# A change to a kernel

A Trainium2 kernel in raw Bass. Each change is traced through the code before it is run; then its result is given, and at the end why.

## The inputs

From the reference program:

~~~python
D_MODEL = 1024
BATCH = 1
SEQ = 1024
DEPTH = 2
GRID_W = 64
CTX_LEN = 256
N_EVEN = (DEPTH + 1) // 2
N_ODD = DEPTH // 2
EPS = 1e-6
ROPE_BASE = 10000.0
BLOCK = 128
F_GROUPS = 4
F_GROUP_DIM = 128
F_WIDTH = F_GROUPS * F_GROUP_DIM
MLA_HEADS = 8
MLA_NOPE = 64
MLA_ROPE = 32
MLA_V = 64
MLA_Q_RANK = 384
MLA_KV_RANK = 256
MLA_WIDTH = MLA_HEADS * MLA_V
MLA_SCALE = 1.0 / math.sqrt(MLA_NOPE + MLA_ROPE)
EVEN_SPLITS = (F_WIDTH, F_WIDTH, MLA_Q_RANK, MLA_KV_RANK, MLA_ROPE, MLA_WIDTH)
EVEN_IN = sum(EVEN_SPLITS)
KV_COL0 = 2 * F_WIDTH + MLA_Q_RANK
KV_COL1 = KV_COL0 + MLA_KV_RANK + MLA_ROPE
EVEN_OUT = F_WIDTH + MLA_WIDTH
GQA_HEADS = 16
GQA_KV_HEADS = 4
GQA_GROUP = GQA_HEADS // GQA_KV_HEADS
GQA_HEAD_DIM = 64
WINDOW = 128
GQA_Q = GQA_HEADS * GQA_HEAD_DIM
GQA_KV = GQA_KV_HEADS * GQA_HEAD_DIM
GQA_WIDTH = GQA_Q
GQA_SCALE = 1.0 / math.sqrt(GQA_HEAD_DIM)
ODD_SPLITS = (GQA_Q, GQA_KV, GQA_KV, GQA_WIDTH)
ODD_IN = sum(ODD_SPLITS)
N_EVEN_2 = (DEPTH + 1) // 2
def setup_inputs(seed=0):
    out = dict(first_inputs(seed))
    for name, value in second_inputs(seed + 1).items():
        if name != "x":
            out[name + "_2"] = value
    return out
def setup_inputs(seed=0):
    import zlib
    import numpy as np
    out = dict(_drawn_inputs(seed))
    spreads = {}
    factors = {'norm_g': 7.305,
     'e_q_norm': 8.0,
     'e_kv_norm': 8.0,
     'o_sink': 8.0,
     'lru_b_a_2': 64.0,
     'lru_b_x_2': 49.539}
    for name, (base, spread) in spreads.items():
        noise = np.random.default_rng([zlib.crc32(name.encode()), seed]).standard_normal(out[name].shape)
        drawn = base * np.exp(spread * noise) if base else spread * noise
        out[name] = __import__('jax').numpy.asarray(drawn.astype(out[name].dtype))
    for name, factor in factors.items():
        out[name] = (out[name] * factor).astype(out[name].dtype)
    return out
~~~

## The kernel

This version passes the check below. Parts that the changes do not touch are left out, as marked.

~~~python
from contextlib import ExitStack
import math
import numpy as np
import concourse.bass as bass
from concourse import mybir
F32 = mybir.dt.float32
F32R = mybir.dt.float32r
BF16 = mybir.dt.bfloat16
U32 = mybir.dt.uint32
ALU = mybir.AluOpType
ACT = mybir.ActivationFunctionType
AX_X = mybir.AxisListType.X
P = 128
D = 1024
KT = D // P
S = 1024
CTX = 256
NL, NCT = S // P, CTX // P
NT = NL + NCT
COLS = S + CTX
# ... lines 21 to 23 left out
MH, M_NOPE, M_ROPE, M_V = 8, 64, 32, 64
M_QK = M_NOPE + M_ROPE
M_QR, M_KVR = 384, 256
M_SCALE = 1.0 / math.sqrt(M_QK)
# ... lines 28 to 41 left out
WS = 3
# ... lines 43 to 48 left out
NCB = 266
CS_WIN, CS_STRICT, NCS = 0, 256, 384
TAB = 1024
def shape_constants():
    f = np.float32
    i = np.arange(P)
    base, stage = np.zeros((P, NCB), f), np.zeros((P, NCS), f)
# ... lines 56 to 77 left out
    mla = np.zeros((P, 2, NT, M_ROPE), f)
# ... lines 79 to 101 left out
class Signalled:
    def __init__(self, own, ins):
        self.own, self.ins, self.sem = own, ins, None
    def then_inc(self, sem, n):
        self.ins.then_inc(sem, n)
        self.own.count[sem.name] = self.own.count.get(sem.name, 0) + n
        self.sem, self.at = sem, self.own.count[sem.name]
        return self
class InOrder:
    def __init__(self, eng, step):
        self.eng, self.step, self.last, self.count = eng, step, None, {}
    def op(self, issue):
        def call(*args, **kwargs):
            if self.last is not None:
                if self.last.sem is None:
                    self.last.then_inc(self.step, 1)
# ... lines 118 to 121 left out
def build(nc, A, out):
    with ExitStack() as ctx:
# ... lines 124 to 128 left out
        with ExitStack() as twins:
            HT_R, MIXT_R, W_R, WORK_R = [
# ... lines 131 to 140 left out
        MOD = sb("MOD", [P, 2, 24, 2])
        ASC = sb("ASC", [P, 2, KT, 2])
# ... lines 143 to 149 left out
        NEG_MAX, SINK_E, RECIP = SMX[:, 0:16], SM[:, 24:40], SM[:, 40:56]
        SUMS = [SMX[:, 16:32], SMX[:, 32:48]]
# ... lines 152 to 171 left out
        HTR = HT_R[:, :].rearrange("p (k c) -> p k c", k=KT)
# ... lines 173 to 179 left out
        w_in = [sem(f"w_in{i}") for i in range(WS)]
# ... lines 181 to 184 left out
        kvt_high, kvb_high, kt_high, q_high, k_high, k_low = [
            sem(n) for n in ("kvt_high", "kvb_high", "kt_high", "q_high", "k_high", "k_low")]
        kvb_v_low = sem("kvb_v_low")
        k_rope_high, k_rope_low, k_rope_all = [sem(f"k_rope_{n}") for n in ("high", "low", "all")]
# ... lines 189 to 202 left out
        s_ready = sem("s_ready")
        p_ready = sem("p_ready")
# ... lines 205 to 255 left out
        def view(eng, key):
            u, _, _, place = units[key]
# ... lines 258 to 262 left out
        def pe_read(eng, key):
            eng.wait_ge(unit_ready, units[key][0] + 1)
        def landed(eng, *keys):
            for key in keys:
                _, b, n, _ = units[key]
                eng.wait_ge(ev[b], n)
# ... lines 269 to 281 left out
        for name, c0 in (("f_gate", 512), ("f_in", 0), ("m_gate", 1696)):
# ... lines 283 to 296 left out
        for name, c0, n in [("g_kv", 1024, 2), ("g_gate", 1536, 4), ("g_q", 0, 4)]:
# ... lines 298 to 302 left out
        for name, c0 in (("r_gate", 1024), ("s_gate", 3072)):
            for m in range(2):
                add(f"{name}{m}", rows_by_tile(r_in, c0 + 256 * m, c0 + 256 * m + 256))
        for name, c0 in (("r_qk", 0), ("r_v", 512), ("s_q", 1536), ("s_k", 2048), ("s_v", 2560)):
# ... lines 307 to 310 left out
        for name, c0 in (("l_x", 2048), ("l_gate", 2560), ("h_gate", 1536), ("h_f", 512), ("h_i", 1024), ("h_q", 0)):
# ... lines 312 to 317 left out
        chunk_at = {name: n for n, (name, _) in enumerate(chunks)}
        def slot_view(n):
            _, src = chunks[n]
            k, w = src.shape[1], src.shape[2]
            return W[:, n % WS, 0:k * w].rearrange("p (k n) -> p k n", k=k)
        def weights(eng, name):
            n = chunk_at[name]
            loads = sum(src is not None for _, src in chunks[n % WS:n + 1:WS])
            eng.wait_ge(w_in[n % WS], 16 * loads)
# ... lines 327 to 381 left out
        O_HIGH = WORK_R[:, 9728:17920].rearrange("p (k c) -> p k c", k=KT)
# ... lines 383 to 398 left out
        def h_cuts(b, i):
            c = slice(i * P, (i + 1) * P)
            t = i - NCT
            if b == 1:
                high = MIXT_R[:, :, c] if i < NCT else O_HIGH[:, :, t * P:(t + 1) * P]
                return [(slice(0, KT), high)]
            if t >= 4:
                high = WORK_R[:, second_high[b]:second_high[b] + 4096].rearrange("p (k c) -> p k c", k=KT)
                return [(slice(0, KT), high[:, :, (t - 4) * P:(t - 3) * P])]
            cc = slice((t % 2) * P, (t % 2 + 1) * P)
            return [(slice(0, 4), MIXT_R[:, t // 2::2, cc]), (slice(4, KT), HTR[:, t // 2::2, cc])]
# ... lines 410 to 415 left out
        h_early = {1: list(range(NCT)), 2: list(range(NCT, NCT + 4)), 3: list(range(NCT, NCT + 4))}
# ... lines 417 to 421 left out
        TG = [(0, 256), (256, 768), (768, 1280)]
        TGL = TG[1:]
        mod_after = dict(zip((3, 5, 7, 9), first_mods))
        late_mods = [(0, 4), (0, 5)] + [(1, m) for m in range(6)]
        late_mod_after = {("f_gate", u): n for n, u in enumerate((3, 5, 8, 10))}
        late_mod_after.update({("f_in", u): 4 + n for n, u in enumerate((1, 3, 5, 8))})
        LATE_MOD = MIXT[:, 4:8, :].rearrange("p k c -> p (k c)")[:, 0:WSLOT].rearrange("p (k n) -> p k n", k=KT)
        def tiles_of(c0, c1):
            return range(c0 // P, c1 // P)
        class Att:
# ... lines 432 to 438 stand in the diff
        mla = Att("mla", [(t, h) for _, t, h, _ in mla_jobs], 0, 1536, 2, 1)
        last_of = {m: j for j, (m, _, _, _) in enumerate(mla_jobs)}
        first_of = {m: j for j, (m, _, _, _) in reversed(list(enumerate(mla_jobs)))}
        half_jobs = first_of[NT]
# ... lines 443 to 458 stand in the diff
        mla_before = [("q", 0), ("qt", 0), ("q", 1), ("qt", 1)]
        for step in list(mla_prep):
            mla_prep[step] = [e for e in mla_prep[step] if e not in mla_before]
        def job_width(j):
            _, t, _, quad = mla_jobs[j]
            return 4 * CTX if quad else COLS
        gqa = Att("gqa", [(t, h) for t in range(NL) for h in range(GH)], len(mla.jobs), 1024, 2, 1)
        def n_keys(att, t):
            if att is mla:
                return CTX if t < NCT else COLS
            return CTX + P * (min(t + 2, NL) - max(t - 1, 0))
        def score_at(att, j):
            o = att.bank0 * 512 + (j % att.bufs) * att.wide
            return PS[:, o:o + att.wide]
# ... lines 473 to 480 left out
        mla.P = [work(3840, 1280), work(5120, 1280)]
        assert chunk_at["mla_held"] - WS == chunk_at["kvb"] and chunk_at["kt_held"] - WS == chunk_at["kvat_held"]
        MLA_SLOT = W[:, chunk_at["mla_held"] % WS, :]
        mla.PT = [work(6400, 1280), MLA_SLOT[:, 0:1280]]
        mla.RX = [MLA_SLOT[:, 1280 + 256 * n:1536 + 256 * n] for n in range(2)]
        neg_of = lambda j: (NEG_MAX[:, 8 + 4 * (mla_jobs[j][1] % 2):12 + 4 * (mla_jobs[j][1] % 2)] if mla_jobs[j][3]
                            else NEG_MAX[:, mla_jobs[j][2]:mla_jobs[j][2] + 1])
        sums_of = lambda j: SUMS[mla_jobs[j][1] % 2][:, 8:12] if mla_jobs[j][3] else SUMS[mla_jobs[j][1] % 2][:, mla_jobs[j][2]:mla_jobs[j][2] + 1]
        gqa.P = [HTv[:, 2 * n:2 * n + 2, 512:1152] for n in range(2)]
        gqa.PT = [HTv[:, 4 + 2 * n:6 + 2 * n, 512:1152] for n in range(2)]
# ... lines 491 to 505 left out
        KVA = W[:, chunk_at["kvat_held"] % WS, :]
        KVAT = W_R[:, chunk_at["kvat_held"] % WS, 0:2560].rearrange("p (k c) -> p k c", k=2)
# ... lines 508 to 514 left out
        KVB_HIGH = W_R[:, chunk_at["kvb"] % WS, 2048:4096].rearrange("p (k s c) -> p k s c", k=2, s=2)
        KVB_LOW = E_HIGH[:, 4:6, 0:512]
        KVB_V_LOW = W_R[:, chunk_at["kvb"] % WS, 0:2048].rearrange("p (k h s c) -> p k h s c", k=2, h=MH, s=2)
        K_HIGH = [WORK_R[:, 15360:16640], WORK_R[:, 16640:17920], W_R[:, chunk_at["qb"] % WS, 2304:3584],
                  W_R[:, chunk_at["kt_held"] % WS, 2560:3840]]
        QAN = [work(3840, 384), work(4224, 384)]
        TMP1 = work(17920, 256)
# ... lines 522 to 527 stand in the diff
        Z = [FS[:, 0], U[:, :, 0, :], U[:, :, 5, :], U[:, :, 2, :], U[:, :, 3, :], U[:, :, 1, :], U[:, :, 7, :], FS[:, 1]]
        ZC = [work(17408, 512).rearrange("p (g c) -> p g c", g=F_G), UT[:, :, P:CTX]]
        FP = [work(16384, 1024).rearrange("p (g r c) -> p g r c", g=F_G, r=2), U[:, :, 4::2, :]]
        KT2 = work(0, 5120).rearrange("p (h c) -> p h c", h=GKV)
        VG = work(5120, 2560).rearrange("p (t n) -> p t n", t=NT)
        KN2 = [work(7680, 512), work(8192, 512)]
        QN2 = [work(8704 + 256 * n, 256) for n in range(4)]
        QT2 = [MIXT[:, :, 0:CTX], HTv[:, :, 0:CTX]] + [
            W[:, g_held, 2048 * n:2048 * (n + 1)].rearrange("p (t c) -> p t c", t=NL) for n in range(2)]
        TMP2 = work(17920, 256)
        SUMT = [work(8192, GH), work(8208, GH)]
# ... lines 539 to 558 left out
        for a in range(SH // 2):
            front, back = stick_chain(a)
            if a:
                front = [u for pair in zip(front[:3], tail) for u in pair] + front[3:]
# ... lines 563 to 565 left out
        decays = [n for n, (_, _, kb) in enumerate(blocks) if kb]
        def cols_of(n):
            _, g, kb = blocks[n]
# ... lines 569 to 585 left out
        HDN, HQN = len(HD), len(HQK)
# ... lines 587 to 591 left out
        NS = LEVELS + 2
# ... lines 593 to 597 left out
        def _(pe):
# ... lines 599 to 709 left out
            def boundary(b, name, first=None, behind=None):
                tiles = [i for bb, i in bounds if bb == b]
                for n, i in enumerate(tiles):
                    pe.wait_ge(mix_low, split_at[b, i] + 1)
                    for half in range(2):
                        bank = open_unit(pe, ("y", b, i, half), "dve" if b < 3 else "act")
                        c = slice(i * P, (i + 1) * P)
                        for k in range(KT):
                            if n == 0:
                                slab_split(f"{name}{half}", k)
                            high, low = HTR[:, k, c], MIXT_R[:, k, c]
# ... lines 721 to 821 left out
            for a in range(MH // 2):
                for c0, c1 in TG:
                    bank = open_unit(pe, ("kt", a, c0), "act" if a == 2 else "dve")
                    fs = slice(a * P, (a + 1) * P)
                    kvb_products(bank[:, 0:c1 - c0], (lambda k: KVB_HIGH[:, k, 0, fs], lambda k: KVB_LOW[:, k, fs]),
                                 (lambda k: KVAT[:, k, c0:c1], lambda k: KVAT_LOW[:, k, c0:c1]))
            def mla_vm(t):
                bank = open_unit(pe, ("vm", t), "act" if t % 2 else "dve")
                ts = slice(t * P, (t + 1) * P)
                kvb_products(bank.rearrange("p (h c) -> p h c", h=MH), (lambda k: KVAT[:, k, ts], lambda k: KVAT_LOW[:, k, ts]),
                             (lambda k: KVB_HIGH[:, k, 1, :].rearrange("p (h c) -> p h c", h=MH), lambda k: KVB_V_LOW[:, k, :, 1, :]))
            def mla_q(m):
                hh, t = mla_groups[m]
                project_n(("qn", m), t, weights(pe, "qb"), 384 * hh, 384 * hh + 384, "dve", k_rows=3, src=QAT)
# ... lines 836 to 839 left out
            def mla_qt(m):
                landed(pe, ("qn", m))
                transposes(("qt", m), [QN[:, h * M_QK:(h + 1) * M_QK] for h in range(4)], "dve", m=M_QK)
            def mla_prepare(steps):
                for what, m in steps:
                    (mla_q if what == "q" else mla_qt)(m)
            pe.wait_ge(dve_to_pe, 3)
            mla_prepare(mla_before[:1])
            pe.wait_ge(kvb_v_low, 1)
            for t in range(NT):
                mla_vm(t)
                if t in (2, 5):
                    mla_prepare(mla_before[1:3] if t == 2 else mla_before[3:])
# ... lines 853 to 855 left out
            def mla_scores(j):
                m, t, h, quad = mla_jobs[j]
                hh, i = divmod(h, 4)
                if i == 0:
                    landed(pe, ("qt", m))
                if m in (0, NCT) and i == 0:
                    for a in range(2):
                        for c0, _ in TG[:1] if m == 0 else TGL:
                            landed(pe, ("kt", a, c0))
                if m == NT:
                    pe.wait_ge(k_low, i + 1)
                if j >= mla.bufs:
                    pe.wait_ge(p_ready, mla.base + j - mla.bufs + 1)
# ... lines 869 to 875 stand in the diff
                        mm(sc[:, o:o + n], q[0], high[:, c:c + n], start=True, stop=False)
                    for o, c, n in at:
                        mm(sc[:, o:o + n], q[0], low[:, c:c + n], start=False, stop=False)
# ... lines 879 to 896 stand in the diff
                            else:
                                head, w = h - 1 + i, mla.PT[(jj - 1 + i) % 2][:, q * P:(q + 1) * P]
# ... lines 899 to 908 stand in the diff
                m = mla_jobs[jj][0]
                if jj == last_of[m]:
                    pe.wait_ge(recip_ready, m + 1)
                    transposes(("rt", "mla", m), [mla.RX[m % 2][:, r * P:(r + 1) * P] for r in range(2)], "dve")
            for t in range(NT):
                landed(pe, ("vm", t))
            pe.wait_ge(k_rope_all, 10)
# ... lines 916 to 930 stand in the diff
            for m in range(2 * NT):
                landed(pe, ("rt", "mla", m))
            pe.wait_ge(unit_ready, len(by_index))
            end_chunk("mla_held")
            pe.sem_inc(layer_done, 1)
# ... lines 936 to 947 left out
            for n in range(4):
                for g, (c0, _) in enumerate(TGL):
# ... lines 950 to 1001 left out
            def gqa_transposes(p):
                t, _ = pairs[p]
# ... lines 1004 to 1258 left out
        def _(act):
# ... lines 1260 to 1264 left out
            def from_dve():
                got[0] += 1
                act.wait_ge(to_act, got[0])
# ... lines 1268 to 1298 left out
            def x_evict(b, i):
                c = slice(i * P, (i + 1) * P)
                bank = take(act, ("xt", b, i, 0), "act")
                if b == 0:
                    f(HTv[:, 0:4, c], heads4(bank), ACT.Copy).then_inc(ev["act"], 1)
                    return
                for q in range(4):
                    if b < 2:
                        j = 0 if i >= NCT else 1
                        ins = f(HTv[:, q, c], bank[:, q * P:(q + 1) * P], ACT.Identity,
                                scale=ASC[:, b, q, j:j + 1], bias=MOD[:, b, q, j:j + 1])
# ... lines 1310 to 1313 left out
            def y_rows(b, i):
                n = bound_at[b, i]
                for half in range(2):
                    bank = take(act, ("y", b, i, half), "act")
                    f(JUNK_OF[b][:, 0:512], bank, ACT.Square, accum_out=SM[:, 4 + half:5 + half])
                    f(YB[n % 2][:, half * 512:(half + 1) * 512], bank, ACT.Copy).then_inc(ev["act"], 1)
                from_dve()
                give(f(SM[:, 7:8], SM[:, 6:7], ACT.Sqrt, scale=1.0 / D, bias=EPSC[:, :]))
            def split_high(name, slab=None):
                high, was = split[name]
                if was is not None:
                    act.wait_ge(w_used, chunk_at[was] + 1)
                w = weights(act, name)
                m = slab_step[name]
                for k in range(0, KT, m):
                    if slab is None or slab == k:
                        f(high[:, k:k + m, :], w[:, k:k + m, :], ACT.Copy).then_inc(w_high, 1)
            def h_split_high(b, i):
                landed(act, ("xt", b, i, 0), ("xt", b, i, 1))
                for ks, high in h_cuts(b, i):
                    f(high, HTv[:, ks, i * P:(i + 1) * P], ACT.Copy).then_inc(h_high, 1)
            def high_parts(i):
                c = slice(i * P, (i + 1) * P)
                f(HTR[:, :, c], MIXT[:, :, c], ACT.Copy).then_inc(mix_high, 1)
# ... lines 1338 to 1391 left out
            def copy_unit(key, dst, n, rows=P):
                bank = take(act, key, "act")
                f(dst, bank[0:rows, 0:n] if len(dst.shape) == 2 else bank[0:rows, 0:n].rearrange("p (h c) -> p h c", h=dst.shape[1]),
                  ACT.Copy).then_inc(ev["act"], 1)
            boundary(0)
            def lower_half(g):
                c0, c1 = TG[g]
                for q in range(4):
                    f(HTv[:, q, c0:c1], HTv[:, q, c0:c1], ACT.Identity,
                      scale=ASC[:, 0, q, g == 0:(g == 0) + 1], bias=MOD[:, 0, q, g == 0:(g == 0) + 1])
                f(E_HIGH[:, 0:4, c0:c1], HTv[:, 0:4, c0:c1], ACT.Copy).then_inc(lower_high, 1)
            def upper_half(g):
                c0, c1 = TG[g]
                act.wait_ge(upper_scaled, g + 1)
                f(E_HIGH[:, 4:KT, c0:c1], HTv[:, 4:KT, c0:c1], ACT.Copy).then_inc(upper_high, 1)
# ... lines 1407 to 1415 left out
            for u, name in enumerate(e_halves):
                what, n = divmod(u, 2)
                for g, (c0, c1) in enumerate(TG):
                    if g == 1 and u + 1 < len(e_halves):
                        split_high(e_halves[u + 1])
                    for r in range(2):
# ... lines 1422 to 1427 left out
                        f(MIXT[:, 2 * what + q, c0:c1], bank[:, 0:c1 - c0], ACT.Silu).then_inc(ev["act"], 1)
            for n, (tag, ka) in enumerate([("l", k) for k in range(NL)] + [("c", k) for k in range(NCT)]):
                if n >= 2:
                    t0, k0 = ([("l", k) for k in range(NL)] + [("c", k) for k in range(NCT)])[n - 2]
                    pe_read(act, ("fo", t0, k0))
                for gp in range(2):
                    bank = take(act, ("fp", tag, ka, gp), "act")
                    f(FP[n % 2][:, 2 * gp:2 * gp + 2, :, :], bank.rearrange("p (g r c) -> p g r c", g=2, r=2), ACT.Copy).then_inc(ev["act"], 1)
                if 1 <= n <= 4:
                    split_high("q_a", 2 * (n - 1))
            def row_rms(key, cols, n, m):
                bank = view(act, key)
                link(f(JUNK1[m], bank[:, 0:cols], ACT.Square, accum_out=SM[:, 40 + n % 2:41 + n % 2]))
                give(f(SM[:, 42 + n % 2:43 + n % 2], SM[:, 40 + n % 2:41 + n % 2], ACT.Sqrt, scale=1.0 / cols, bias=EPSC[:, :]))
            for n in range(NT + 1):
                if n < NT:
                    row_rms(("qa", n), M_QR, n, 0)
                if n:
                    t = n - 1
                    copy_unit(("qat", t), QAT[:, :, t * P:(t + 1) * P], 384)
                if 4 <= n < 8:
                    split_high("kv_a", 2 * (n - 4))
            for n in range(NT + 1):
                if n < NT:
                    row_rms(("kva", n), M_KVR, n, 1)
                if n:
                    t = n - 1
                    c = slice(t * P, (t + 1) * P)
                    bank = view(act, ("kvt", t))
                    f(KPT[64:96, c], bank[64:96, 256:384], ACT.Copy)
                    f(KVAT[:, :, c], bank[:, 0:256].rearrange("p (k c) -> p k c", k=2), ACT.Copy).then_inc(kvt_high, 1)
                if n == 4:
                    w = weights(act, "kvb")
                    for k in range(2):
                        f(KVB_HIGH[:, k].rearrange("p s (h c) -> p s h c", h=MH), w[:, k, :].rearrange("p (h s c) -> p s h c", h=MH, s=2),
                          ACT.Copy, scale=VC[:, VA["kv_norm"] + k:VA["kv_norm"] + k + 1]).then_inc(kvb_high, 1)
            f(K_HIGH[0][64:96, :], KPT[64:96, :], ACT.Copy).then_inc(k_rope_high, 1)
            for a in range(3):
                for c0, c1 in TG:
                    bank = view(act, ("kt", a, c0))
                    for r in range(2):
                        dst = KT1[0:64, 2 * a + r, c0:c1] if a == 2 else K_HIGH[2 * a + r][0:64, c0:c1]
                        ins = f(dst, bank[64 * r:64 * r + 64, 0:c1 - c0], ACT.Copy)
                    ins.then_inc(ev["act"] if a == 2 else kt_high, 1)
# ... lines 1472 to 1485 stand in the diff
                if t in (2, 5):
# ... lines 1487 to 1514 stand in the diff
            h_split_high(1, late[1])
            act.wait_ge(stream_out, 2)
            for n in range(NT):
                copy_unit(("gv", n), VG[:, n, :], 256)
                copy_unit(("gkt", n), KT2[:, :, n * P:(n + 1) * P], 512)
# ... lines 1520 to 1531 left out
            for n in range(4):
                for m in range(NL // 2):
                    copy_unit(("gqt", m, n), QT2[n][:, 2 * m:2 * m + 2, :], 512)
                    if m == 1 and n < 2:
                        split_high(f"g_q{n + 2}")
            def gqa_weigh(p):
                t, a = pairs[p]
                from_dve()
                if p >= 2:
                    pe_read(act, ("pt", "gqa", p - 2, pair_units(p - 2) - 1))
                main, tail = pair_at(p)
                for i in range(2):
                    h = 2 * a + i
                    if has_tail(p):
                        f(gqa.P[p % 2][:, i, 512:640], tail[:, i, :], ACT.Exp, bias=NEG_MAX[:, h:h + 1], scale=G_SCALE,
                          accum_out=SUMT[t % 2][:, h:h + 1])
                    f(gqa.P[p % 2][:, i, 0:512], main[:, i, :], ACT.Exp, bias=NEG_MAX[:, h:h + 1], scale=G_SCALE,
                      accum_out=SUMS[t % 2][:, h:h + 1]).then_inc(pair_weighed, 1)
            for p in range(len(pairs) + 2):
                if 1 <= p <= len(pairs):
                    if p >= 3:
                        pe_read(act, ("pv", "gqa", p - 3))
                    copy_unit(("pt", "gqa", p - 1, 0), gqa.PT[(p - 1) % 2][:, 0, 0:512], 512)
                if p < len(pairs):
                    gqa_weigh(p)
                if p < len(pairs) and pairs[p][1] == GH // 2 - 1:
                    act.wait_ge(sink_ready, pairs[p][0] + 1)
                    f(SINK_E, SINK_E, ACT.Exp).then_inc(sink_exp, 1)
# ... lines 1560 to 1600 left out
            for name, dst, scale in (("s_q", SQT, S_SCALE), ("s_k", SKT, 1.0)):
                split_high("s_k" if name == "s_q" else "s_v")
                for c0, c1 in TGL:
                    for q in (1, 3):
                        bank = take(act, (name, q, c0), "act")
                        f(dst[:, q, c0 - CTX:c1 - CTX], bank, ACT.Copy, scale=scale).then_inc(ev["act"], 1)
# ... lines 1607 to 1610 left out
            def stick_weights(n):
# ... lines 1612 to 1615 left out
                f(SPT[n % 2][:, :, 0:w], z_at(n)[:, :, 0:w], ACT.Exp).then_inc(weight_ready, 1)
            def stick_decay(n):
                if n in decays:
# ... lines 1619 to 1622 left out
                    f(SF[k % 2][:, 0:w], PS[:, 512:512 + w], ACT.Exp, scale=-1.0).then_inc(decay_out, 1)
            for n in range(len(blocks) + 2):
# ... lines 1625 to 1630 left out
                if n < len(blocks):
                    f(e, e, ACT.Ln, bias=1.0).then_inc(ln_ready, 1)
# ... lines 1633 to 1650 left out
            def lru_gates(ct):
                if ct >= 2:
                    act.wait_ge(lru_done, ct - 1)
                for gate in range(2):
                    b0 = VB["b_a" if gate == 0 else "b_x"] + ct
                    for half in range(2):
                        bank = take(act, ("lg", ct, gate, half), "act")
                        dst = LR[ct % 2][:, half * 512:half * 512 + 512] if gate == 0 else LX[:, ct, half * 512:half * 512 + 512]
                        f(dst, bank, ACT.Sigmoid, bias=VC[:, b0:b0 + 1]).then_inc(ev["act"], 1)
# ... lines 1660 to 1675 left out
            def by_tiles(name, dst, q, g, c0):
                bank = take(act, (name, q, c0), "act")
                f(dst[:, 4 * g:4 * g + 4, q, :], bank.rearrange("p (t c) -> p t c", t=4), ACT.Copy).then_inc(ev["act"], 1)
# ... lines 1679 to 1707 left out
            for t in range(NL + 1):
                for s in range(NS):
                    n = t * NS + s
                    if t < NL:
                        act.wait_ge(diff_ready, n + 1)
                        f(HD[n % HDN], HD[n % HDN], ACT.Exp).then_inc(decay_ready, 1)
# ... lines 1714 to 1732 left out
        def _(dve):
# ... lines 1734 to 1795 left out
            def split_low(name, slab=None):
                w = weights(dve, name)
                m = slab_step[name]
                for n in range(KT // m):
                    if slab is not None and slab != n:
                        continue
                    ks = slice(m * n, m * n + m)
                    dve.wait_ge(w_high, slabs_before[name] + n + 1)
                    v.tensor_tensor(low_of(name)[:, ks, :], w[:, ks, :], high_of(name)[:, ks, :], ALU.subtract).then_inc(w_low, 1)
            def h_split_low(b, i):
                c = slice(i * P, (i + 1) * P)
                for n, (ks, high) in enumerate(h_cuts(b, i)):
                    dve.wait_ge(h_high, h_before[b, i] + n + 1)
                    v.tensor_tensor(HTR[:, ks, c], HTv[:, ks, c], high, ALU.subtract).then_inc(h_low, 1)
# ... lines 1810 to 1834 left out
            def low_parts(b, i):
                c = slice(i * P, (i + 1) * P)
                dve.wait_ge(mix_high, split_at[b, i] + 1)
                v.tensor_tensor(MIXT_R[:, :, c], MIXT[:, :, c], HTR[:, :, c], ALU.subtract).then_inc(mix_low, 1)
# ... lines 1839 to 1907 left out
            def copy_unit(key, dst, n, rows=P):
                bank = take(dve, key, "dve")
                v.tensor_copy(dst, bank[0:rows, 0:n]).then_inc(ev["dve"], 1)
# ... lines 1911 to 1928 left out
            def low_half(g, n):
                c0, c1 = TG[g]
                ks = slice(4 * n, 4 * n + 4)
                dve.wait_ge((lower_high, upper_high)[n], g + 1)
                v.tensor_tensor(HTR[:, ks, c0:c1], HTv[:, ks, c0:c1], E_HIGH[:, ks, c0:c1], ALU.subtract).then_inc(first_low, 1)
# ... lines 1934 to 1963 left out
            for u, name in enumerate(e_halves[:4]):
                what, n = divmod(u, 2)
# ... lines 1966 to 2020 left out
            def kvt_low(t):
# ... lines 2022 to 2024 left out
                v.tensor_tensor(KVAT_LOW[:, :, c], bank[:, 0:256].rearrange("p (k c) -> p k c", k=2), KVAT[:, :, c],
                                ALU.subtract).then_inc(ev["dve"], 1)
            for t in range(NT):
# ... lines 2028 to 2040 left out
                if t in (6, 8):
                    w = weights(dve, "kvb")
                    dve.wait_ge(kvb_high, 2)
                    for k in range(2):
# ... lines 2045 to 2047 left out
                        ins = v.scalar_tensor_tensor(KVB_V_LOW[:, k, :, 1, :] if half else heads4(KVB_LOW[:, k], MH), raw, g,
                                                     heads4(KVB_HIGH[:, k, half], MH), ALU.mult, ALU.subtract)
# ... lines 2050 to 2052 left out
            v.tensor_tensor(KT1R[64:96, 0, :], KPT[64:96, :], K_HIGH[0][64:96, :], ALU.subtract).then_inc(k_rope_low, 1)
# ... lines 2054 to 2057 left out
            for a in (0, 1, 3):
                for g, (c0, c1) in enumerate(TG):
                    bank = take(dve, ("kt", a, c0), "dve")
                    if a < 2:
                        dve.wait_ge(kt_high, 3 * a + g + 1)
                    for r in range(2):
                        h, src = 2 * a + r, bank[64 * r:64 * r + 64, 0:c1 - c0]
                        if a < 2:
                            ins = v.tensor_tensor(KT1R[0:64, h, c0:c1], src, K_HIGH[h][0:64, c0:c1], ALU.subtract)
                        else:
                            ins = v.tensor_copy(KT1[0:64, h, c0:c1], src)
                    ins.then_inc(ev["dve"], 1)
            def mla_q(m):
                t = mla_groups[m][1]
                bank = take(dve, ("qn", m), "dve")
                src, dst = heads4(bank[:, 0:384]), heads4(QN)
                if m:
                    pe_read(dve, ("qt", m - 1))
                v.tensor_copy(dst[:, :, 0:M_NOPE], src[:, :, 0:M_NOPE])
                rope(dst[:, :, M_NOPE:], src[:, :, M_NOPE:], C2[:, t], S2[:, t], heads4(TMP1[:, 0:128]), 4, M_ROPE).then_inc(ev["dve"], 1)
            def mla_qt(m):
# ... lines 2079 to 2087 stand in the diff
            mla_prepare(mla_before[:1])
            for t in range(NT):
                if t % 2 == 0:
                    copy_unit(("vm", t), VM[:, t, :], 512)
                if t in (2, 5):
# ... lines 2093 to 2098 stand in the diff
                        top = SM[:, 8:12]
                        link(v.tensor_reduce(top, heads4(score_at(mla, j)[:, 0:4 * CTX]), AX_X, ALU.max))
                    else:
# ... lines 2102 to 2111 stand in the diff
                        n = 2 if quad else 1
                        bank = take(dve, ("pv", "mla", jj), "dve")
                        mix = MIXT[:, 4 + h // 2:4 + h // 2 + n, t * P:(t + 1) * P]
                        v.tensor_tensor(mix, mix, heads4(bank[:, 0:n * P], n), ALU.mult).then_inc(ev["dve"], 1)
                    if jj == last_of[m]:
# ... lines 2117 to 2129 stand in the diff
            def gqa_k(t):
                if t >= 2:
                    pe_read(dve, ("gkt", t - 2))
                bank = take(dve, ("gk", t), "dve")
                kn = KN2[t % 2].rearrange("p (h r c) -> p h r c", h=GKV, r=2)
# ... lines 2135 to 2155 left out
            for u in range(4 * NL):
                n, t = divmod(u, NL)
                bank = take(dve, ("gq", t, n), "dve")
                if u >= 4:
                    m = (u - 4) // 2
                    pe_read(dve, ("gqt", m % (NL // 2), m // (NL // 2)))
# ... lines 2162 to 2164 left out
            def gqa_out(p):
                t, a = pairs[p]
                bank = take(dve, ("pv", "gqa", p), "dve")
                m = MIXT[:, a, CTX + t * P:CTX + (t + 1) * P]
# ... lines 2169 to 2255 left out
            for name, dst, scale in (("s_q", SQT, S_SCALE), ("s_k", SKT, 1.0)):
                split_low("s_k" if name == "s_q" else "s_v")
                for c0, c1 in TGL:
                    for q in (0, 2):
                        bank = take(dve, (name, q, c0), "dve")
                        v.tensor_scalar(dst[:, q, c0 - CTX:c1 - CTX], bank, scale, None, ALU.mult).then_inc(ev["dve"], 1)
# ... lines 2262 to 2268 left out
            def stick_acc(n):
                a, g, _ = blocks[n]
# ... lines 2271 to 2460 left out
        def _(pool):
# ... lines 2462 to 2492 left out
            def log_decays():
                order = InOrder(pool, pool_step)
                sub, copy = order.op(nc.gpsimd.tensor_tensor), order.op(nc.gpsimd.tensor_copy)
                pool.wait_ge(logs_ready, 1)
                pool.wait_ge(layer_done, 5)
                for n in range(NL * NS):
                    t, s = divmod(n, NS)
                    d, b = HD[n % HDN], HB[:, t, :, :]
                    if n >= HDN:
                        pt, ps = divmod(n - HDN, NS)
                        pool.wait_ge(dve_to_pe, 8 + pt * (LEVELS + 1) + min(ps, LEVELS) + 1)
                    if s < LEVELS:
# ... lines 2505 to 2509 left out
                        sub(dd[:, :, 0:hf], mid, bb[:, :, 0:hf], ALU.subtract)
                        ins = sub(dd[:, :, hf:size], bb[:, :, hf:size], mid, ALU.subtract)
                    elif s == LEVELS:
                        ins = copy(heads4(d), b)
                    else:
                        ins = sub(heads4(d), b[:, :, P - 1:P].to_broadcast([P, HH, P]), b, ALU.subtract)
# ... lines 2516 to 2518 left out
            pe_read(pool, ("f_gate", 0, 0))
            for n, (l, m) in enumerate(late_mods):
                if n:
                    pe_read(pool, ("mod",) + late_mods[n - 1])
# ... lines 2523 to 2525 left out
            copy = nc.gpsimd.tensor_copy
            pool.wait_ge(k_rope_high, 1)
            for h in range(1, 4):
                copy(K_HIGH[h][64:96, :], K_HIGH[0][64:96, :]).then_inc(k_rope_all, 1)
            for h in range(4, MH):
                copy(KT1[64:96, h, :], KPT[64:96, :]).then_inc(k_rope_all, 1)
# ... lines 2532 to 2537 stand in the diff
                    pe_read(pool, ("rt", "gqa", t - 1, 1))
                nc.gpsimd.tensor_copy(gqa.RX.rearrange("p a (h c) -> p a h c", h=2),
                                      RECIP.rearrange("p (a h) -> p a h", h=2).unsqueeze(3).to_broadcast([P, GH // 2, 2, 64])).then_inc(recip_ready, 1)
            def o_out_low(s_):
                n, k = divmod(s_, KT)
# ... lines 2543 to 2545 left out
                nc.gpsimd.tensor_tensor(low_of(name)[:, k, :], w[:, k, :], high_of(name)[:, k, :], ALU.subtract).then_inc(w_low, 1)
            for b in range(1, 5):
# ... lines 2548 to 2554 left out
                ns = [n for n, (bb, _) in enumerate(bounds) if bb == b]
# ... lines 2556 to 2590 left out
        def _(sp):
            for n, (name, src) in enumerate(chunks):
                if src is None:
                    continue
                if n >= WS:
                    sp.wait_ge(w_used, n - WS + 1)
                sp.dma_start(slot_view(n), src).then_inc(w_in[n % WS], 16)
# ... lines 2598 to 2617 left out
~~~

## The check

Each version is built for the chip and then run in the instruction-level simulator with its race detector on. The run must end, and the outputs must be finite and agree with the reference within bounds. A version can fail by a data race, a semaphore race, a deadlock, NaN or inf, wrong values, a read of memory that it has not written, or a refusal by the build. The simulator fills memory that was never written with NaN and refuses most reads of bytes that still belong to an earlier tile. The race detector takes semaphore waits and drains, with what follows from them, as order. Queue order serves between TensorE's matmuls and transposes, except in the row-tile case below; on another engine it does not order a compute instruction's write after an earlier compute instruction's read, whatever the distance. It also counts as data races, when nothing orders them, two engines on one PSUM bank and 32-partition quadrant, reads included; two matmuls from different row tiles of one tiling mode into one bank and quadrant; and two Pool instructions in which different Q7 cores both read or both write the same 16 partitions, the cores being counted from each operand's start partition. A wait on an engine's compute instruction covers its earlier compute instructions. Most reads of SBUF or PSUM bytes last written under another tensor's name are refused, padding included.

## Change 1, to the kernel above

~~~diff
--- before.py
+++ after.py
@@ -432,7 +432,7 @@
             def __init__(self, name, jobs, base, wide, bufs, lag):
                 self.name, self.jobs, self.base, self.wide, self.bufs, self.lag = name, jobs, base, wide, bufs, lag
                 self.bank0 = BANKS - wide * bufs // 512
-                self.steps = len(jobs) + lag + 4
+                self.steps = len(jobs) + lag + 2
                 self.heads = 1 + max(h for _, h in jobs)
         mla_groups = [(0, t) for t in range(NT)] + [(1, t) for t in (2, 3, 4, 5, 0, 1, 6, 7, 8, 9)]
         mla_jobs = [(m, t, 4 * hh + h, t < NCT) for m, (hh, t) in enumerate(mla_groups) for h in range(1 if t < NCT else 4)]
@@ -443,16 +443,8 @@
         assert all(j % 2 == h % 2 for j, (_, _, h, quad) in enumerate(mla_jobs) if not quad)
         mla_prep = {}
         for m, (_, t) in enumerate(mla_groups[1:], 1):
-            j = first_of[m - 1]
-            if t == 0:
-                steps = (j, j + 2)
-            elif t == 1:
-                steps = (j - 1, j)
-            elif mla_groups[m - 1][1] == 1:
-                steps = (j - 1, j)
-            else:
-                steps = (j, j + 2)
-            for step, what in zip(steps, ("q", "qt")):
+            j = first_of[m]
+            for step, what in zip((j - 2, j - 1) if t == 1 or m == 2 else (j - 3, j - 1), ("q", "qt")):
                 mla_prep.setdefault(step, []).append((what, m))
         for step in mla_prep:
             mla_prep[step].sort(key=lambda e: (e[1], e[0] == "qt"))
@@ -522,6 +514,8 @@
         JUNK1 = [work(4608, 384), KVA[:, 3264:3520]]
         KT1 = HT[:, :].rearrange("p (h c) -> p h c", h=MH)
         KT1R = HT_R[:, :].rearrange("p (h c) -> p h c", h=MH)
+        K_SPARE = W_R[:, chunk_at["mla_held"] % WS, 1792:3072]
+        SECOND_HIGH = [K_SPARE] + [KT1R[:, i, :] for i in range(3)]
         UT = work(0, 5120).rearrange("p (g c) -> p g c", g=F_G)
         U = UT[:, :, CTX:].rearrange("p g (a c) -> p g a c", a=8)
         FS = work(15360, 2048).rearrange("p (j g c) -> p j g c", j=4, g=F_G)
@@ -869,7 +863,7 @@
                 sc = score_at(mla, j)
                 for i in range(4) if quad else (i,):
                     q = [part[0:M_QK, i, :] for part in QT1[m % 2]]
-                    high = KT1R[0:M_QK, i, :] if hh else K_HIGH[i][0:M_QK, :]
+                    high = (SECOND_HIGH if hh else K_HIGH)[i][0:M_QK, :]
                     low = KT1R[0:M_QK, 4 * hh + i, :]
                     at = [(CTX * i, 0, CTX)] if quad else [(c, c, n) for c, n in pieces(mla, j, 0, COLS)]
                     for o, c, n in at:
@@ -879,18 +873,19 @@
                     for o, c, n in at:
                         last = mm(sc[:, o:o + n], q[1], high[:, c:c + n], start=False, stop=True)
                 last.then_inc(s_ready, 1)
-                mla_prepare(mla_prep.get(j, []))
             def mla_values(jj):
                 _, t, h, quad = mla_jobs[jj]
                 if not quad and jj % 2 == 0:
                     return
                 for i in (jj,) if quad else (jj - 1, jj):
-                    for k in range((job_width(i) + 511) // 512):
+                    for k in range(2 if i == jj else 3):
                         landed(pe, ("pt", "mla", i, k))
                 bank = open_unit(pe, ("pv", "mla", jj), "dve")
                 n = (CTX if quad else COLS) // P
                 for a in range(2 if quad else 1):
                     for q in range(n):
+                        if q == 8:
+                            landed(pe, ("pt", "mla", jj, 2))
                         for i in range(2):
                             if quad:
                                 head, w = h + 2 * a + i, mla.PT[jj % 2][:, ((2 * a + i) * n + q) * P:((2 * a + i) * n + q + 1) * P]
@@ -899,10 +894,11 @@
                             last = mm(bank[64 * i:64 * i + 64, a * P:(a + 1) * P], VM[:, q, head * M_V:(head + 1) * M_V], w,
                                       start=q == 0, stop=q == n - 1)
                 finish_unit(last)
-            def mla_transposes(jj):
-                pe.wait_ge(p_ready, mla.base + jj + 1)
+            def mla_transposes(jj, ks):
+                if ks[0] == 0:
+                    pe.wait_ge(p_ready, mla.base + jj + 1)
                 n = job_width(jj) // P
-                for k, q in enumerate(range(0, n, 4)):
+                for k, q in list(enumerate(range(0, n, 4)))[ks[0]:ks[-1] + 1]:
                     transposes(("pt", "mla", jj, k), [mla.P[jj % 2][:, (q + r) * P:(q + r + 1) * P] for r in range(min(4, n - q))],
                                "act" if k % 2 == 0 else "dve")
             def mla_scale(jj):
@@ -916,15 +912,17 @@
             set_ring(pe, mla.bank0)
             J = len(mla_jobs)
             for j in range(mla.steps):
+                jj = j - mla.lag - 1
+                if 0 <= jj < J:
+                    mla_transposes(jj, (0, 1))
                 if j < J:
                     mla_scores(j)
-                jj = j - mla.lag - 2
+                if 0 <= jj < J:
+                    mla_transposes(jj, (2,))
+                mla_prepare(mla_prep.get(j, []))
                 if 0 <= jj < J:
                     mla_values(jj)
-                jj = j - mla.lag - 1
-                if 0 <= jj < J:
-                    mla_transposes(jj)
-                jj = j - mla.lag - 3
+                jj = j - mla.lag - 2
                 if 0 <= jj < J:
                     mla_scale(jj)
             set_ring(pe, BANKS)
@@ -1472,14 +1470,6 @@
             def mla_qt(m):
                 bank = view(act, ("qt", m))
                 f(QT1[m % 2][0][0:M_QK], bank[0:M_QK, :].rearrange("p (h c) -> p h c", h=4), ACT.Copy).then_inc(q_high, 1)
-            def mla_k(i):
-                if i == 0:
-                    for a in (2, 3):
-                        for c0, _ in TG:
-                            landed(act, ("kt", a, c0))
-                    act.wait_ge(k_rope_all, 10)
-                act.wait_ge(s_ready, mla.base + half_jobs - 4 + i + 1)
-                f(KT1R[0:M_QK, i, :], KT1[0:M_QK, 4 + i, :], ACT.Copy).then_inc(k_high, 1)
             for t in range(NT):
                 if t % 2:
                     copy_unit(("vm", t), VM[:, t, :], 512)
@@ -1487,28 +1477,25 @@
                     mla_qt(0 if t == 2 else 1)
             J = len(mla_jobs)
             for j in range(mla.steps):
-                jj = j - mla.lag
-                if 0 <= jj < J:
-                    if jj >= 2:
-                        pe_read(act, ("pt", "mla", jj - 2, (job_width(jj - 2) - 1) // 512))
-                    from_dve()
-                    cols = CTX if mla_jobs[jj][3] else COLS
-                    for i in range(job_width(jj) // cols):
-                        c = slice(i * cols, (i + 1) * cols)
-                        ins = f(mla.P[jj % 2][:, c], score_at(mla, jj)[:, c], ACT.Exp, bias=neg_of(jj)[:, i:i + 1], scale=M_SCALE,
-                                accum_out=sums_of(jj)[:, i:i + 1])
-                    ins.then_inc(p_ready, 1)
-                for what, m in mla_prep.get(j, []):
-                    if what == "qt":
-                        mla_qt(m)
-                if half_jobs - 3 <= j <= half_jobs:
-                    mla_k(j - half_jobs + 3)
                 jj = j - mla.lag - 1
                 if 0 <= jj < J:
                     for k, c in enumerate(range(0, job_width(jj), 512)):
                         if k % 2 == 0:
                             m = min(512, job_width(jj) - c)
                             copy_unit(("pt", "mla", jj, k), mla.PT[jj % 2][:, c:c + m], m)
+                for what, m in mla_prep.get(j, []):
+                    if what == "qt":
+                        mla_qt(m)
+                if j < J:
+                    if j >= 2:
+                        pe_read(act, ("pt", "mla", j - 2, (job_width(j - 2) - 1) // 512))
+                    from_dve()
+                    cols = CTX if mla_jobs[j][3] else COLS
+                    for i in range(job_width(j) // cols):
+                        c = slice(i * cols, (i + 1) * cols)
+                        ins = f(mla.P[j % 2][:, c], score_at(mla, j)[:, c], ACT.Exp, bias=neg_of(j)[:, i:i + 1], scale=M_SCALE,
+                                accum_out=sums_of(j)[:, i:i + 1])
+                    ins.then_inc(p_ready, 1)
             late = boundary(1)
             split_high("g_kv1")
             h_split_high(1, late[0])
@@ -2079,9 +2066,6 @@
                 bank = take(dve, ("qt", m), "dve")
                 dve.wait_ge(q_high, m + 1)
                 v.tensor_tensor(QT1[m % 2][1][0:M_QK], heads4(bank[0:M_QK, :]), QT1[m % 2][0][0:M_QK], ALU.subtract).then_inc(ev["dve"], 1)
-            def mla_k(i):
-                dve.wait_ge(k_high, i + 1)
-                v.tensor_tensor(KT1R[0:M_QK, 4 + i, :], KT1[0:M_QK, 4 + i, :], KT1R[0:M_QK, i, :], ALU.subtract).then_inc(k_low, 1)
             def mla_prepare(steps):
                 for what, m in steps:
                     (mla_q if what == "q" else mla_qt)(m)
@@ -2093,6 +2077,10 @@
                     mla_prepare(mla_before[1:3] if t == 2 else mla_before[3:])
             J = len(mla_jobs)
             for j in range(mla.steps):
+                jj = j - mla.lag - 1
+                if 0 <= jj < J:
+                    n = min(512, job_width(jj) - 512)
+                    copy_unit(("pt", "mla", jj, 1), mla.PT[jj % 2][:, 512:512 + n], n)
                 if j < J:
                     dve.wait_ge(s_ready, mla.base + j + 1)
                     if mla_jobs[j][3]:
@@ -2102,10 +2090,7 @@
                         top = SM[:, 4 + j % 4:5 + j % 4]
                         link(v.tensor_reduce(top, score_at(mla, j)[:, 0:COLS], AX_X, ALU.max))
                     give(v.tensor_scalar(neg_of(j), top, -M_SCALE, None, ALU.mult))
-                    mla_prepare(mla_prep.get(j, []))
-                    if half_jobs - 3 <= j <= half_jobs:
-                        mla_k(j - half_jobs + 3)
-                jj = j - mla.lag - 2
+                mla_prepare(mla_prep.get(j, []))
                 if 0 <= jj < J:
                     m, t, h, quad = mla_jobs[jj]
                     if quad or jj % 2:
@@ -2117,13 +2102,7 @@
                         dve.wait_ge(p_ready, mla.base + jj + 1)
                         v.reciprocal(RECIP[:, 0:4], sums_of(jj) if quad else SUMS[t % 2][:, h - 3:h + 1])
                         v.tensor_copy(heads4(mla.RX[m % 2]), RECIP[:, 0:4].unsqueeze(2).to_broadcast([P, 4, 64])).then_inc(recip_ready, 1)
-                jj = j - mla.lag - 1
-                if 0 <= jj < J:
-                    for k, c in enumerate(range(0, job_width(jj), 512)):
-                        if k % 2 == 1:
-                            n = min(512, job_width(jj) - c)
-                            copy_unit(("pt", "mla", jj, k), mla.PT[jj % 2][:, c:c + n], n)
-                jj = j - mla.lag - 3
+                jj = j - mla.lag - 2
                 if 0 <= jj < J and jj == last_of[mla_jobs[jj][0]]:
                     m, t, _, _ = mla_jobs[jj]
                     into_mix(("rt", "mla", m), 4 + 2 * mla_groups[m][0], t * P, 2)
@@ -2532,6 +2511,14 @@
             pool.wait_ge(k_rope_low, 1)
             for h in range(1, 4):
                 copy(KT1R[64:96, h, :], KT1R[64:96, 0, :]).then_inc(k_rope_all, 1)
+            for a in (2, 3):
+                for c0, _ in TG:
+                    landed(pool, ("kt", a, c0))
+            for i in range(4):
+                pool.wait_ge(s_ready, mla.base + (half_jobs - 4 + i if i else 1))
+                copy(SECOND_HIGH[i][0:M_QK, :], KT1[0:M_QK, 4 + i, :]).then_inc(k_high, 1)
+                pool.wait_ge(k_high, i + 1)
+                nc.gpsimd.tensor_tensor(KT1R[0:M_QK, 4 + i, :], KT1[0:M_QK, 4 + i, :], SECOND_HIGH[i][0:M_QK, :], ALU.subtract).then_inc(k_low, 1)
             def gqa_rows(t):
                 pool.wait_ge(gqa_recip, t + 1)
                 if t:
~~~

### Trace

1. Diff hunks in order.
   - `Att.steps` becomes `len(jobs) + lag + 2`.
   - `mla_prep` now places "q" and "qt" from `first_of[m]`.
   - `K_SPARE` (`W_R` slot of `mla_held`, 1792:3072) and `SECOND_HIGH` are new.
   - `mla_scores` takes `SECOND_HIGH` for hh=1. Its `mla_prepare` call moves out.
   - `mla_values` waits late for unit 2. `mla_transposes` takes a range `ks`.
   - The PE loop becomes: pt 0,1; scores; pt 2; prepare; values; scale.
   - ACT loses `mla_k`. Its loop becomes: pt copies; qt; Exp of job j.
   - DVE loses `mla_k`. Its loop becomes: pt 1; max; prepare; values; scale.
   - Pool gains four copies (`k_high`) and four subtractions (`k_low`).

2. Job numbers. A group with t<2 gives one quad job, any other gives four. First half: 2 + 8*4 = 34 jobs, so `half_jobs` = 34. Second half, t = 2,3,4,5: m=10..13 at jobs 34..49. Then m=14 (t=0) is job 50, m=15 (t=1) is job 51, m=16 (t=6) starts at 52. J = 68. Steps = 68+1+2 = 71, so the last j is 70. Scale uses jj = j-3, at most 67, so every job is reached. The count closes.

3. Does `K_SPARE` overlap its neighbours in the slot? PT[1] is 0:1280, RX is 1280:1792, and 1792+1280 = 3072. That slot is also `kvb`'s: `KVB_HIGH` at 2048:4096 and `KVB_V_LOW` at 0:2048. PE reads these in the kt and vm products. Pool's first copy waits `s_ready >= mla.base + 1`, which PE raises only after `landed(pe, ("vm", t))` for all t. The old readers are finished. Lines 491 to 514 are partly left out, so another tenant there cannot be excluded or shown.

4. Are the other `SECOND_HIGH` rows free when written? Rows i=1..3 are `KT1R[:, i-1]`, the low parts of heads 0..2. For i=1 Pool waits base+31, meaning jobs 0..30 have scored. Group 9 is jobs 30..33 and its head 0 is job 30. For i=2 and 3 the waits are base+32 and base+33, after jobs 31 and 32. Each matches the last read of that low row. PE waits `k_low >= i+1` at jobs 34..37 before reading both parts. This closes.

5. Pool cores. The new operands start at partition 0 with 96 rows, so partitions 64..95 fall to cores 4 and 5. The earlier copies start at partition 64, hence cores 0 and 1. The Trainium skill's GPSIMD page says that consecutive Pool instructions are no barrier between cores. The new block waits for `s_ready`, raised after PE's `pe.wait_ge(k_rope_all, 10)`, and 3+4+3 = 10 counts every earlier copy. Copy to subtraction is ordered by `pool.wait_ge(k_high, i + 1)`. Both are SBUF operands, legal for Pool. The in-place subtraction follows the copy that read the same bytes.

6. `mla_prep`, first trips. m=1 gives (-1, 0), both removed because they are in `mla_before`. m=2, first job 2, gives (0, 1). m=3, first 6, gives (3, 5). m=4, first 10, gives (7, 9). For m=3, q at step 3 needs qt 2, issued at step 1. The DVE `pe_read(dve, ("qt", m - 1))` is satisfied.

7. Middle trips. m=10, first 34: (31, 33). m=13, first 46: (43, 45). m=14, first 50, t=0: (47, 49). Is q 14 at step 47 behind qt 13 at step 45? Yes. QT1[m%2] is rewritten at `first_of[m]-1`, after group m-2 has scored. These close.

8. The trips around the second quads. m=15, first 51, t==1: (49, 50). m=16, first 52, t=6, m≠2: (49, 51). Step 49 thus holds qt 14, q 15 and q 16. Sorting by `(e[1], e[0] == "qt")` leaves qt 14, q 15, q 16. Step 50 holds qt 15 and step 51 holds qt 16. So q 16 precedes qt 15. The old table gave q 16 to step 50, sorted after qt 15.

9. Does anything require qt 15 before q 16? DVE's `mla_q(16)` runs `pe_read(dve, ("qt", m - 1))`, a wait for PE to finish unit ("qt", 15), before filling the single `QN`. Thus DVE stands in step 49 until PE runs the qt 15 of step 50. `landed(pe, ("qn", 15))` is not the obstacle, as DVE finished q 15 first. The question is whether PE can reach qt 15 while DVE stands there.

10. PE from q 16 onward. `mla.bank0` = 8 - 1536*2/512 = 2, so `set_ring(pe, mla.bank0)` leaves banks 0 and 1 for units. Take q 16 in bank x. Next, `mla_values(47)`: 47 is odd and not quad, so it opens ("pv","mla",47), bank 1-x, evicted by DVE. `mla_scale(46)` opens nothing, since 46 is not last of m=13. Step 50 opens ("pt","mla",48,0), back in bank x. That bank holds q 16, whose eviction is exactly the DVE copy that waits for qt 15. The next unit, ("pt","mla",48,1), needs bank 1-x, whose pv 47 is also evicted by DVE after q 16. Scores 50 and unit ("pt","mla",48,2) still stand between PE and qt 15.

11. Is there an escape? The body of `open_unit` is left out, but two units in one PSUM bank need the first evicted before it is overwritten, and the ring has two banks against five openings from q 16 to qt 15 (pv 47, pt 48 k=0,1,2, qt 15). ACT cannot free either bank, because both evictions belong to DVE. The cycle is: DVE `mla_q(16)` waits for PE qt 15; PE pt 48 waits for DVE's eviction of q 16. It holds on every schedule.

12. Do the earlier steps run? At step j PE issues pt 0 and pt 1 of job j-2, which ACT and DVE evict first in their own step j. Scores j wait `p_ready` of job j-2, raised by ACT in step j-2. ACT's qt waits for a PE unit that follows scores j, and DVE's max of j precedes its own q and qt. The orders agree in steps 0 to 48. In `mla_values`, quad jobs wait 2 units (width 1024). For pairs, job jj waits 2 units and then unit 2 at q == 8, which is columns 1024:1280 and matches.

13. Weighing. The new Pool accesses are ordered by `s_ready`, `k_high` and `k_low`. The preparation table is not sound at m=16: q 16 at step 49 sits before qt 15 at step 50, with one `QN` buffer and a two-bank ring. The forecast is that DVE and PE lock in the second half of the MLA loop, around job 48, whatever the timing.

Verdict before the run: it deadlocks (chance of passing: 3 in 100).

### Result

The version deadlocked.

~~~text
DeadlockException: Deadlock detected!
simulate(): machine quiescent with 21 timeline(s) still parked — deadlock:
  Core 0: PE waits for DVE, DVE waits for PE.
  Core 0: PE is stuck at I-5084 (Matmult, kernel.py:662): dve_evicted (Sem141) is 211 and must be >= 212. DVE I-25396 (TensorTensor, kernel.py:119) would add 1, but comes 5 instructions after I-25387, where DVE is stuck; 490 more instructions would add to it.
  Core 0: DVE is stuck at I-25387 (EventSemaphore, just before kernel.py:119): unit_ready (Sem139) is 385 and must be >= 389. PE I-5087 (Matmult, kernel.py:6
~~~

## Trying a fix

Steps 8 to 11 found it. PE needs `dve_evicted` 212, has 211; DVE needs `unit_ready` 389, likely ("qt", 15), has 385. The message is cut there. `m == 2` names only the first group after t=1; a repair can give m=16 the same steps, (50, 51).

~~~diff
--- before.py
+++ after.py
@@ -445,5 +445,5 @@
         for m, (_, t) in enumerate(mla_groups[1:], 1):
             j = first_of[m]
-            for step, what in zip((j - 2, j - 1) if t == 1 or m == 2 else (j - 3, j - 1), ("q", "qt")):
+            for step, what in zip((j - 2, j - 1) if 1 in (t, mla_groups[m - 1][1]) else (j - 3, j - 1), ("q", "qt")):
                 mla_prep.setdefault(step, []).append((what, m))
         for step in mla_prep:
~~~

Only m=16 moves: its q goes to step 50, where the sort puts qt 15 first, and its qt stays at step 51. PE can then finish qt 15 before DVE waits for it. In step 51 the pt units of job 49 follow q 16, whose eviction no longer waits on a later unit. The table stays the same for all other groups. The remaining risk is a race in the new Pool copies or in an unseen tenant of `K_SPARE`, which the lock could have hidden; the printed waits cover the visible ones. Chance of passing: 82 in 100.

The patched version passed the check.

The pass confirms that moving q 16 behind qt 15 removes the lock. The patch cures the fault and gives up one step of lead for q 16; the rest of the change stays. A second `QN` buffer, with the wait moved back one group, would be another place to mend. Naming ("qt", 15) rested on left-out lines, but the message fits it: if the unit that brought `unit_ready` to 385 is pv 47, the three units of pt 48 are 386 to 388 and qt 15 is 389. The `K_SPARE` and Pool lines passed with it but were not tested alone, and the patched version was not run on a chip.

## Why change 1 failed

The deciding rule is that every wait needs an increment that can still be reached; it comes from the code and the message. Before the change, the branch for `mla_groups[m - 1][1] == 1` gave q 16 to step 50, where the sort put it after qt 15. A chip would be harmed: the debugging page of the Trainium skill names unsatisfiable semaphore waits as a cause of kernel hangs.

The trace in hindsight. Steps 8 to 11 decided it, and they hold. Step 11 rested on the left-out body of `open_unit`; the `dve_evicted` wait on which PE is stuck settles that doubt. Step 3 left open another tenant of `K_SPARE` in left-out lines, and the deadlock does not speak to it. The patched version leaves the `K_SPARE` and Pool lines unchanged and passed the simulator's check, which leaves the chip open.

To carry over. When a software-pipelined schedule table is rewritten as a general formula, list its entries where group lengths change, and check that the transpose that frees each buffer can be issued while the buffer's refill still waits for it, counting the PSUM banks that the producer needs in between.
